# A change to a kernel

A Trainium2 kernel in raw Bass for eight cores. Each change is traced through the code before it is run; then its result is given, and at the end why.

## The inputs

From the reference program:

~~~python
D_MODEL = 1024
BATCH = 8
SEQ = 2048
DEPTH = 1
DEC_BATCH = 32
DEC_SEQ = 1
PAST_LEN = 16384
HEAD_DIM = 64
A_HEADS = 8
A_GROUPS = ((128, 1), (512, 4), (2048, 16))
A_WIDTH = A_HEADS * HEAD_DIM
B_HEADS = D_MODEL // HEAD_DIM
B_WIDTH = B_HEADS * HEAD_DIM
DECAY_LORA = 64
AAA_LORA = 64
GATE_LORA = 160
D_FF = -(-8 * D_MODEL // (3 * 256)) * 256
ROPE_THETA = 10000.0
NORM_EPS = 1e-6
GN_EPS = 64e-5
STREAM_BLOCK = 128
A_COLS = len(A_GROUPS) * 3 * A_WIDTH
SHIFT_COLS = 3 * B_WIDTH + DECAY_LORA + AAA_LORA + GATE_LORA
IN_COLS = A_COLS + SHIFT_COLS + 2 * D_MODEL
def setup_inputs(seed: int = 0) -> dict:
    key = jax.random.key(seed)
    ks = jax.random.split(key, 32)
    nrm = jax.random.normal
    buf_lens = [min(w, PAST_LEN) for (w, _) in A_GROUPS]
    return {
        'x_prompt': nrm(ks[0], (BATCH, SEQ, D_MODEL), jnp.float32),
        'x_sample': nrm(ks[1], (DEC_BATCH, DEC_SEQ, D_MODEL), jnp.float32),
        'cache_kv_g1': nrm(ks[2], (DEPTH, DEC_BATCH, buf_lens[0], 2, A_HEADS, HEAD_DIM), jnp.float32),
        'cache_kv_g2': nrm(ks[3], (DEPTH, DEC_BATCH, buf_lens[1], 2, A_HEADS, HEAD_DIM), jnp.float32),
        'cache_kv_g3': nrm(ks[4], (DEPTH, DEC_BATCH, buf_lens[2], 2, A_HEADS, HEAD_DIM), jnp.float32),
        'state_shift': nrm(ks[5], (DEPTH, DEC_BATCH, SHIFT_COLS), jnp.float32),
        'state_wkv': 0.3 * nrm(ks[6], (DEPTH, DEC_BATCH, B_HEADS, HEAD_DIM, HEAD_DIM), jnp.float32),
        'norm_mix': 1.0 + 0.05 * nrm(ks[7], (DEPTH, D_MODEL), jnp.float32),
        'w_in': nrm(ks[8], (DEPTH, D_MODEL, IN_COLS), jnp.float32) * D_MODEL ** -0.5,
        'mu_shift': jax.random.uniform(ks[9], (DEPTH, SHIFT_COLS), jnp.float32),
        'w0': -1.0 + 0.5 * nrm(ks[10], (DEPTH, B_WIDTH), jnp.float32),
        'w2': 0.5 * nrm(ks[11], (DEPTH, DECAY_LORA, B_WIDTH), jnp.float32) * DECAY_LORA ** -0.5,
        'a0': 0.1 * nrm(ks[12], (DEPTH, B_WIDTH), jnp.float32),
        'a2': 0.5 * nrm(ks[13], (DEPTH, AAA_LORA, B_WIDTH), jnp.float32) * AAA_LORA ** -0.5,
        'g2': nrm(ks[14], (DEPTH, GATE_LORA, B_WIDTH), jnp.float32) * GATE_LORA ** -0.5,
        'k_k': 0.85 + 0.05 * nrm(ks[15], (DEPTH, B_WIDTH), jnp.float32),
        'k_a': 1.0 + 0.05 * nrm(ks[16], (DEPTH, B_WIDTH), jnp.float32),
        'r_k': 0.1 * nrm(ks[17], (DEPTH, B_HEADS, HEAD_DIM), jnp.float32),
        'gn_w': 1.0 + 0.05 * nrm(ks[18], (DEPTH, B_WIDTH), jnp.float32),
        'gn_b': 0.02 * nrm(ks[19], (DEPTH, B_WIDTH), jnp.float32),
        'w_proj_a': nrm(ks[20], (DEPTH, A_WIDTH, D_MODEL), jnp.float32) * A_WIDTH ** -0.5,
        'w_proj_b': nrm(ks[21], (DEPTH, B_WIDTH, D_MODEL), jnp.float32) * B_WIDTH ** -0.5,
        'w_out': nrm(ks[22], (DEPTH, D_MODEL, D_MODEL), jnp.float32) * D_MODEL ** -0.5,
        'norm_ffn': 1.0 + 0.05 * nrm(ks[23], (DEPTH, D_MODEL), jnp.float32),
        'w_gate': nrm(ks[24], (DEPTH, D_MODEL, D_FF), jnp.float32) * D_MODEL ** -0.5,
        'w_up': nrm(ks[25], (DEPTH, D_MODEL, D_FF), jnp.float32) * D_MODEL ** -0.5,
        'w_down': nrm(ks[26], (DEPTH, D_FF, D_MODEL), jnp.float32) * D_FF ** -0.5,
        'norm_final': 1.0 + 0.05 * nrm(ks[27], (D_MODEL,), jnp.float32),
    }
~~~

## The kernel

This version passes the check below. Parts that the changes do not touch are left out, as marked.

~~~python
import numpy as np
from contextlib import ExitStack
import concourse.bass as bass
import concourse.mybir as mybir
from concourse.bass_utils import run_bass_kernel_spmd
F32 = mybir.dt.float32
BF16 = mybir.dt.bfloat16
ALU = mybir.AluOpType
AF = mybir.ActivationFunctionType
AX = mybir.AxisListType
D = 1024
T = 2048
NB = 16
NS = 4
A_COLS = 4608
SH = 3360
# ... lines 17 to 48 left out
    ss_, tt_ = np.arange(128)[:, None], np.arange(128)[None, :]
# ... lines 50 to 59 left out
        self.sem, self.n, self.new, self.at = sem, 0, {}, at
    def by(self, *key):
        self.n += 1
        self.new[key] = self.n
        return self.sem, 1
    def to(self, *key):
        return self.sem, self.at[key] if self.at else 1
def build(tables):
# ... lines 68 to 81 left out
    w_pa_d = din("w_proj_a", [512, D])
    w_pb_d = din("w_proj_b", [D, D])
# ... lines 84 to 119 left out
    w_in_v = w_in_d.rearrange("(kc p) c -> p kc c", p=128)
    counts = {}
    with ExitStack() as st:
        def sem(name):
            return st.enter_context(nc.semaphore(name))
# ... lines 125 to 128 left out
        def sb(stack, name, shape, dt):
            uid[0] += 1
            return stack.enter_context(nc.sbuf_tensor(f"t{uid[0]}_{name}", list(shape), dt))
        ps = st.enter_context(nc.psum_tensor("ps", [128, 4096], F32))
        pb = [ps[:, i * 512:(i + 1) * 512] for i in range(8)]
        pbh = [t_.bitcast(BF16) for t_ in pb]
        ident = sb(st, "ident", [128, 128], F32)
# ... lines 136 to 149 left out
            n.ss = sb(ph, tag + "ss", [128, 4 * (NB + 1)], F32)
# ... lines 151 to 320 left out
        def B_sync(s):
            s.dma_start(out=hT_d, in_=hT[:]).then_inc(d_spill, 16)
            for t in range(NQ + 5):
# ... lines 324 to 374 left out
                for b in ((2 * NB, t) if t == 2 * NB + 1 else (t,) if 2 * NB + 1 < t < NQ else ()):
                    if b >= 2 * NB + 3:
                        s.wait_ge(*BV.to("oq", b - 3))
                    tok = blk(b)[2]
# ... lines 379 to 537 left out
        def B_exp_act(a, b, u):
# ... lines 539 to 542 left out
            for hh in range(4):
                h = 4 * u + hh
                ins = a.activation(out=Pq[u][:, hh, c0:256], in_=pb[4 + 2 * u + hh % 2][:, hh // 2 * 256 + c0:hh // 2 * 256 + 256], func=AF.Exp, scale=0.125,
                                   bias=nm[b % 2][:, h:h + 1], accum_out=nr[b % 3][:, 0, 512 + h:513 + h])
# ... lines 547 to 597 left out
        def B_pool(p):
# ... lines 599 to 601 left out
            for t in range(NQ + 4):
# ... lines 603 to 620 left out
                if t == 2 * NB:
# ... lines 622 to 625 left out
                    for q in range(3):
                        src = A_COLS + q * 1024
# ... lines 628 to 787 left out
        NU, LAG_P, LAG_C, LAG_O = 32, 4, 5, 9
        DP, DV, DA, DG = count("DP"), count("DV"), count("DA"), count("DG")
        d_dc, d_dc2, d_dcp = sem("d_rwkv_const"), sem("d_rwkv_const2"), sem("d_rwkv_const_cast")
        d_hc, d_ob, d_wkvp = [sem(f"d_hchunk{i}") for i in range(2)], [sem(f"d_ob_out{i}") for i in range(2)], sem("d_wkvp_out")
# ... lines 792 to 796 left out
        cols8 = sb(dx, "cols8", [128, 5, 8], F32)
        gnc = sb(dx, "gnc", [128, 2, 8], F32)
        hw0, ha0, c2ka, hrk = [sb(dx, n_, [128, 8], F32) for n_ in ("hw0", "ha0", "c2ka", "hrk")]
# ... lines 800 to 802 left out
        bo2 = sb(dx, "bo2", [128, 2], F32)
        cen = sb(dx, "cen", [128, 128], F32)
# ... lines 805 to 809 left out
        with ExitStack() as ph2:
            AR = [sb(ph2, f"AR{i}", [128, 4, 2, 512], BF16) for i in range(3)]
            Bf = [sb(ph2, f"Bf{i}", [128, 4, 512], BF16) for i in range(2)]
            Kf = [sb(ph2, f"Kf{i}", [128, 4, 512], BF16) for i in range(2)]
            G1 = [sb(ph2, f"G1{i}", [128, 8, 2, 64], BF16) for i in range(2)]
# ... lines 815 to 818 left out
            rr, kq, kk, kk2, dec, al, kf = [sb(ph2, n_, [128, 512], F32) for n_ in ("rr", "kq", "kk", "kk2", "dec", "al", "kf")]
# ... lines 820 to 826 left out
            G2 = [sb(ph2, f"G2{i}", [128, 8, 2, 64], BF16) for i in range(2)]
            BK = [sb(ph2, f"BK{i}", [128, 2, 8, 64], BF16) for i in range(2)]
            Vt2 = [sb(ph2, f"Vt2{i}", [128, 8, 64], BF16) for i in range(2)]
# ... lines 830 to 833 left out
            Uu = [sb(ph2, f"Uu{i}", [128, 4, 64], BF16) for i in range(2)]
            Mst = sb(ph2, "Mst", [128, 4, 64], F32)
            Mtm = sb(ph2, "Mtm", [128, 4, 64], F32)
            M0 = [sb(ph2, f"M0{i}", [128, 4, 64], BF16) for i in range(4)]
            ysb = sb(ph2, "ysb", [128, 512], F32)
            yc = [sb(ph2, f"yc{i}", [128, 4, 512], F32) for i in range(2)]
            var = sb(ph2, "var", [128, 4, 8], F32)
            rstd = [sb(ph2, f"rstd{i}", [128, 4, 8], F32) for i in range(2)]
            bv = sb(ph2, "bv", [128, 512], F32)
            so = sb(ph2, "so", [128, 512], F32)
            ob = [Wr[:, 14592:15104], sb(ph2, "ob1", [128, 512], BF16)[:]]
        E0, E1, C0_, C1, C2 = 0, 1, 5, 6, 7
# ... lines 846 to 860 left out
        for e_ in range(NU):
            for lt_, _ in tiles_of(e_):
                first_tile[e_, lt_] = len(first_tile)
        order = list(first_tile)
        def D_pool(p):
            for dst, src in ((bonesb[:], bones_d), (eye2, i64x2_d), (maskG[:], maskG_d), (maskL[:], maskL_d)):
# ... lines 867 to 872 stand in the diff
                if i >= 2:
                    p.wait_ge(*DV.to("mix", *order[i - 2]))
                if n:
                    p.wait_ge(*DG.to("save", e - 4, lt))
# ... lines 877 to 882 stand in the diff
                if lt == 8 + a_:
                    cg = e // 4
                    b4 = "p (b t) -> p b t"
                    p.wait_ge(*DA.to("gam", e))
                    p.wait_ge(*DV.to("mix", e, 4 + a_))
                    p.tensor_tensor(out=AR[cg % 3][:, a_, 1, :].rearrange(b4, b=4), in0=rr[:].rearrange(b4, b=4), in1=gam[:, :, 1:129], op=ALU.mult).then_inc(*DG.by("R", e))
                    p.wait_ge(*DA.to("ginv", e))
                    p.wait_ge(*DV.to("k2", e))
                    p.tensor_tensor(out=Kf[cg % 2][:, a_, :], in0=kf[:], in1=dec[:], op=ALU.mult).then_inc(*DG.by("KT", e))
                if hh == 0 and n == 3 and lt == 8 + a_:
                    p.wait_ge(*DP.to("proj", e, lt))
                    for q in range(3):
                        src = A_COLS + q * 1024 + 512 + a_ * 128
                        p.dma_start(out=Ws[:, :, q * 512 + a_ * 128:q * 512 + (a_ + 1) * 128], in_=w_in_v[:, :, src:src + 128]).then_inc(d_ws[a_], 16)
            p.wait_ge(*DP.to("proj", NU - 1, 11))
# ... lines 898 to 909 stand in the diff
            p.wait_ge(d_dcp, 64)
        def D_sync(s):
            s.dma_start(out=hc[0][:], in_=hT_d[:, :, 0:512]).then_inc(d_hc[0], 16)
            for dst, src in ((mu_c[:], mu_c_d), (cols8[:], cols8_d), (w2a2[:], w2a2_d), (bo2[:], bo2_d)):
                s.dma_start(out=dst, in_=src).then_inc(d_dc, 16)
            for dst, src in ((cen[:], cen_d), (gnc[:], gnc_d), (g2a[:], g2_d[0:128, :]), (g2b[:], g2_d[128:160, :])):
                s.dma_start(out=dst, in_=src).then_inc(d_dc2, 16)
            for t in range(NU + LAG_O):
                hh, n, a_, cg = unit(t)
                if t % 4 == 0 and cg < 7:
                    if t:
                        s.wait_ge(*DP.to("proj", t - 1, 11))
                    k = (cg + 1) % 4
                    s.dma_start(out=hc[(cg + 1) % 2][:], in_=hT_d[:, :, k * 512:(k + 1) * 512]).then_inc(d_hc[(cg + 1) % 2], 16)
                if t < 16 and a_ == 0:
                    s.wait_ge(*DA.to("lw", t))
                    s.dma_start(out=lw_d[n], in_=lw[:]).then_inc(d_lwout, 16)
                if 16 <= t < NU and a_ == 1:
                    s.wait_ge(*DP.to("gate", 4 * (cg - 3) + 3))
# ... lines 929 to 937 stand in the diff
                    oh, on, oa, _ = unit(o)
                    s.wait_ge(*DV.to("ob", o))
                    s.dma_start(out=obT_d[:, 4 * oh + oa, on * 512:(on + 1) * 512], in_=ob[o % 2]).then_inc(d_ob[o % 2], 16)
                if t < 16 and a_ == 2:
                    s.wait_ge(*DV.to("xh", t))
                    s.dma_start(out=xg_d[n, 0:128, :], in_=xg[cg % 3][:]).then_inc(d_xgout, 16)
                    s.dma_start(out=xg_d[n, 128:160, :], in_=xh[cg % 3][:]).then_inc(d_xgout, 16)
                if 15 <= t < NU - 1 and a_ == 3:
                    s.wait_ge(*DP.to("al", t))
                    s.wait_ge(d_lwout, 64)
                    s.dma_start(out=lw[:], in_=lw_d[(t - 15) // 4]).then_inc(d_lwin, 16)
            s.wait_ge(d_ob[0], 16 * 16)
            s.wait_ge(d_ob[1], 16 * 16)
            s.wait_ge(d_wkvp, 32)
        def D_tensor(pe):
            def mm(out, lhsT, rhs, start=True, stop=True):
                return pe.matmul(out, lhsT=lhsT, rhs=rhs, start=start, stop=stop, skip_group_check=True)
            def hv(hp):
                return slice(hp * 64, (hp + 1) * 64)
            def proj(e, lt, bk):
                cg = e // 4
# ... lines 959 to 961 left out
            def grams(p, src, key):
                cg, q = p // 4, p % 4
                for j in range(2):
                    tok = slice(q * 128 + j * 64, q * 128 + j * 64 + 64)
# ... lines 966 to 969 left out
            def step(p, k):
                for g in range(8):
                    for hp in range(2):
                        lo = slice(0 if k < 5 else 1, 1 if k == 1 else 2)
                        ins = mm(S01[hv(hp), g, lo, :], Lt[hv(hp), g, :], NW[hv(hp), g, lo, :] if k > 1 else G1[p % 2][hv(hp), g, lo, :])
                ins.then_inc(*DP.by("NW", p, k))
                if k < 6:
                    for g in range(8):
                        for hp in range(2):
                            ins = mm(S2[hv(hp), g * 64:(g + 1) * 64], NW[hv(hp), g, 0, :] if k > 1 else G1[p % 2][hv(hp), g, 0, :], Lt[hv(hp), g, :])
                    ins.then_inc(*DP.by("L", p, k))
            def rhs_rows(c, j):
                cg, q, b_ = c // 4, c % 4, c % 2
                if j == 0:
                    pe.wait_ge(*DV.to("W", c, 5))
                tok = slice(q * 128 + j * 64, q * 128 + j * 64 + 64)
# ... lines 986 to 998 left out
            def solve_rows(c, j):
                pe.wait_ge(*DA.to("R", c, j))
                for a_ in range(4):
                    for hp in range(2):
                        ins = mm(pb[C0_][hv(hp), 256 + a_ * 64:256 + (a_ + 1) * 64], Wf[c % 2][hv(hp), j * 4 + a_, :], Rh[hv(hp), a_, :])
                ins.then_inc(*DP.by("U", c, j))
            def state(c, j):
                b_ = c % 2
                for a_ in range(4):
                    for hp in range(2):
                        mm(pb[C1][hv(hp), a_ * 64:(a_ + 1) * 64], BK[b_][hv(hp), 1, j * 4 + a_, :], Vt2[b_][hv(hp), j * 4 + a_, :], j == 0 and a_ == 0, False)
                pe.wait_ge(*DA.to("U", c, j))
                for a_ in range(4):
# ... lines 1012 to 1029 stand in the diff
                e, p, c, o = t, t - LAG_P, t - LAG_C, t - LAG_O
                if t == LAG_C:
                    pe.wait_ge(d_dc2, 64)
                isE, isP, isC, isO = e < NU, 0 <= p < NU, 0 <= c < NU, o >= 0
                hh, n, a_, cg = unit(e)
                oh, on, oa, og = unit(o)
                if isE:
                    if a_ == 0:
                        pe.wait_ge(d_hc[cg % 2], 16 * (cg // 2 + 1))
                    if n == 0:
                        if hh == 0 and a_ == 0:
                            pe.wait_ge(d_ws[4], 64)
                        elif hh:
                            pe.wait_ge(d_ws[a_], 48)
                    if n == 3:
# ... lines 1045 to 1051 stand in the diff
                        ins.then_inc(*DP.by("praw", e))
                    if a_ == 0 and hh == 0:
                        if e:
                            pe.wait_ge(*DV.to("A", e - 1))
                        proj(e, 12, E1)
                    if a_ == 2 and hh == 0:
                        pe.wait_ge(*DV.to("A", e - 1))
                        proj(e, 13, E1)
                        pe.wait_ge(*(DA.to("Vt2", p - 1) if p >= 1 else DA.to("al", e - 1)))
                        proj(e, 14, E0)
                        pe.wait_ge(*DV.to("mix", e, 14))
                    elif e:
                        pe.wait_ge(*(DA.to("Vt2", p - 1) if p >= 1 else DA.to("al", e - 1)))
                    proj(e, a_, E0)
                if isP:
                    if p % 4 == 0:
                        pe.wait_ge(*DV.to("A", p + 3))
                        pe.wait_ge(*DG.to("KT", p + 3))
                    if p:
                        pe.wait_ge(*DV.to("W", p - 1, 5))
                    grams(p, Bf, "G1")
                if isC:
                    if c:
                        pe.wait_ge(*DA.to("U", c - 1, 1))
# ... lines 1076 to 1082 stand in the diff
                        pe.wait_ge(*DV.to("ob", o - 1))
                    mm(pb[C2][:, :], bonesb[:], rk[og % 3][:, oa, :]).then_inc(*DP.by("bonus", o))
                if isE:
                    if a_ == 0 and hh == 0:
                        pe.wait_ge(*DV.to("mix", e, 12))
                    elif a_ == 2 and hh == 0:
                        pe.wait_ge(*DV.to("mix", e, 13))
# ... lines 1090 to 1092 left out
                if isC:
                    solve_rows(c, 0)
                if isP:
                    if p:
                        pe.wait_ge(*DA.to("L", p - 1, 5))
                    cp, q = p // 4, p % 4
                    for j in range(2):
                        tok = slice(q * 128 + j * 64, q * 128 + j * 64 + 64)
                        for ap in range(4):
                            for hp in range(2):
                                ins = mm(S2[hv(hp), (j * 4 + ap) * 64:(j * 4 + ap + 1) * 64], AR[cp % 3][hv(hp), ap, 0, tok], Bf[cp % 2][hv(hp), ap, tok])
                    ins.then_inc(*DP.by("L0", p))
                if isE:
                    pe.wait_ge(*DV.to("mix", e, a_))
# ... lines 1107 to 1113 stand in the diff
                if isP:
                    pe.wait_ge(*DV.to("G1", p))
# ... lines 1116 to 1126 stand in the diff
                        pe.wait_ge(d_lwin, 16 * (n + 1))
                    else:
                        pe.wait_ge(*DA.to("lw", e - a_))
                    ac = slice((4 * hh + a_) * 128, (4 * hh + a_ + 1) * 128)
                    mm(pb[E1][:, :], w2a2[0:64, ac], lw[0:64, :]).then_inc(*DP.by("dec", e))
                if isC:
                    rhs_rows(c, 1)
                if isP:
                    pe.wait_ge(*DV.to("G2", p))
                    pe.wait_ge(*DV.to("L0", p))
                    step(p, 1)
# ... lines 1138 to 1142 left out
                if isP:
# ... lines 1144 to 1148 left out
                    for s_, src in enumerate((Bf, Kf)):
                        for j in range(2):
                            tok = slice(q * 128 + j * 64, q * 128 + j * 64 + 64)
# ... lines 1152 to 1158 left out
                if isC:
                    state(c, 1)
                if isP:
                    if isE:
                        pe.wait_ge(*DA.to("al", e))
                    else:
                        pe.wait_ge(*DA.to("Vt2", p - 1))
                    vtt = pbh[E0].rearrange("p (g t) -> p g t", g=16)
                    for j in range(2):
                        tok = slice(q * 128 + j * 64, q * 128 + j * 64 + 64)
                        for ap in range(4):
# ... lines 1170 to 1175 stand in the diff
                        pe.wait_ge(d_xgin, 32 * (on + 1))
# ... lines 1177 to 1193 stand in the diff
                        pe.wait_ge(*DA.to("BK", p))
                    else:
                        pe.wait_ge(*DA.to("dec", e))
                    for b_ in range(4):
                        for hp in range(2):
# ... lines 1199 to 1237 stand in the diff
                isE, isP, isC = e < NU, 0 <= p < NU, 0 <= c < NU
                hh, n, a_, cg = unit(e)
                def shifted(lt):
                    i = first_tile[e, lt]
                    ct, bk = gct(hh, lt), dict(tiles_of(e))[lt]
                    a.wait_ge(*DP.to("proj", e, lt))
                    if i >= 2:
                        a.wait_ge(*DV.to("mix", *order[i - 2]))
                        a.wait_ge(*DG.to("save", *order[i - 2]))
                    a.activation(out=tmix[i % 2][0:wide(lt), 1:513], in_=pb[bk][0:wide(lt), :], func=AF.Identity, scale=mu_c[0:wide(lt), ct:ct + 1]).then_inc(*DA.by("tmix", e, lt))
                if isE:
# ... lines 1249 to 1269 left out
                if isC:
                    a.wait_ge(*DP.to("R", c, 0))
                    a.copy(out=Rh[:].rearrange("p a i -> p (a i)"), in_=pb[C0_][:, 0:256]).then_inc(*DA.by("R", c, 0))
                if isE:
                    shifted(4 + a_)
                if isC:
                    a.wait_ge(*DP.to("U", c, 0))
                    a.copy(out=Uu[0][:].rearrange("p a i -> p (a i)"), in_=pb[C0_][:, 256:512]).then_inc(*DA.by("U", c, 0))
                if isE:
                    shifted(8 + a_)
                    a.wait_ge(*DV.to("mix", e, 4 + a_))
                    if e:
# ... lines 1282 to 1287 stand in the diff
                        a.wait_ge(*DG.to("KT", e - 1))
                    a.activation(out=dec[:], in_=pb[E1][:, :], func=AF.Tanh, scale=0.5, bias=hw0[:, 4 * hh + a_:4 * hh + a_ + 1]).then_inc(*DA.by("dec", e))
                if isC:
                    a.wait_ge(*DP.to("R", c, 1))
                    a.copy(out=Rh[:].rearrange("p a i -> p (a i)"), in_=pb[C0_][:, 0:256]).then_inc(*DA.by("R", c, 1))
                if isP:
                    evac_NL(a, p, 1)
                if isE:
                    a.wait_ge(*DP.to("al", e))
# ... lines 1297 to 1302 stand in the diff
                if isP:
                    a.wait_ge(*DP.to("BK", p))
                    a.copy(out=BK[p % 2][:].rearrange("p s g t -> p (s g t)"), in_=pbh[E1]).then_inc(*DA.by("BK", p))
                if isE:
                    a.wait_ge(*DV.to("cs", e, 3))
                    d4 = dec[:].rearrange("p (b t) -> p b t", b=4)
                    a.activation(out=gam[:, :, 1:129], in_=d4, func=AF.Exp, scale=-C0D / 2).then_inc(*DA.by("gam", e))
                    a.activation(out=gC[cg % 3][:, a_, :], in_=d4[:, :, 127], func=AF.Exp, scale=-C0D / 2).then_inc(*DA.by("gC", e))
                if isP:
                    evac_NL(a, p, 2)
                    a.wait_ge(*DP.to("Vt2", p))
                    a.copy(out=Vt2[p % 2][:].rearrange("p g t -> p (g t)"), in_=pbh[E0][:, 0:512]).then_inc(*DA.by("Vt2", p))
                if isE:
                    a.wait_ge(*DA.to("gC", e))
                    a.activation(out=dec[:], in_=dec[:], func=AF.Exp, scale=C0D / 2, bias=cst[:, 0:1]).then_inc(*DA.by("ginv", e))
# ... lines 1318 to 1337 stand in the diff
        def evac_NL(a, p, k):
            if k < 5:
                a.wait_ge(*DP.to("L", p, k))
                a.copy(out=NW[:, :, 0, :], in_=S01[:, :, 0, :]).then_inc(*DA.by("N", p, k))
            else:
                a.wait_ge(*DP.to("L", p, k))
            a.copy(out=Lt[:].rearrange("p g t -> p (g t)"), in_=S2[:, :]).then_inc(*DA.by("L", p, k))
        def D_vector(v):
            def tt_(out, in0, in1, op=ALU.mult):
                return v.tensor_tensor(out=out, in0=in0, in1=in1, op=op)
            def settled(*key):
                v.wait_ge(*DV.to(*key))
# ... lines 1350 to 1357 left out
                v.tensor_scalar(out=dst, in0=src, scalar1=s1, scalar2=s2, op0=ALU.mult, op1=ALU.add).then_inc(*DV.by("col"))
# ... lines 1359 to 1364 left out
            for t in range(NU + LAG_O):
                e, p, c, o = t, t - LAG_P, t - LAG_C, t - LAG_O
                isE, isP, isC, isO = e < NU, 0 <= p < NU, 0 <= c < NU, o >= 0
                hh, n, a_, cg = unit(e)
                oh, on, oa, og = unit(o)
                if o == 0:
                    v.wait_ge(d_dc2, 64)
                def col(i):
                    return cols8[:, i, 4 * hh + a_:4 * hh + a_ + 1]
                def mix(lt, dst):
                    i = first_tile[e, lt]
                    w_, ct, bk = wide(lt), gct(hh, lt), dict(tiles_of(e))[lt]
# ... lines 1377 to 1382 stand in the diff
                    settled("Mzero", c)
                if isE:
                    if a_ == 0 and hh == 0:
                        if e:
                            v.wait_ge(*DP.to("al", e - 1))
                            v.wait_ge(d_lwout, 16 * n)
                        mix(12, lw[:])
                    if a_ == 2 and hh == 0:
                        if n == 3:
                            v.wait_ge(d_xgout, 96)
                        mix(13, xg[cg % 3][:])
# ... lines 1394 to 1397 left out
                if isP:
                    v.wait_ge(*DP.to("G1", p))
                    tt_(G1[p % 2][:], S01, maskG8).then_inc(*DV.by("G1", p))
                if isO:
                    v.wait_ge(*DP.to("bonus", o))
                    tt_(bv[:], pb[C2][:, :], Vf[og % 3][:, oa, :]).then_inc(*DV.by("bv", o))
                if isE:
                    mix(4 + a_, kq[:])
                if isP:
                    v.wait_ge(*DP.to("L0", p))
                    tt_(Lt[:], S2[:, :].rearrange("p (g t) -> p g t", g=8), maskL8).then_inc(*DV.by("L0", p))
                    settled("G1", p)
# ... lines 1410 to 1417 stand in the diff
                if isP:
# ... lines 1419 to 1436 stand in the diff
                    v.wait_ge(*DP.to("M", c, 1))
                    fl = "p a i -> p (a i)"
                    tt_(Mtm[:].rearrange(fl), pb[C1][:, 0:256], Mst[:].rearrange(fl), ALU.add).then_inc(*DV.by("Mtm", c))
                    settled("Mtm", c)
                    gcb = gC[c // 4 % 3][:, :, c % 4:c % 4 + 1].broadcast_to([128, 4, 64])
                    tt_(M0[2 * ((c + 1) % 2)][:], Mtm[:], gcb).then_inc(*DV.by("M0", c, 1))
                    tt_(Mst[:], Mtm[:], gcb).then_inc(*DV.by("Mst", c))
                if isP:
                    evac_W(v, p, 1)
                if isE:
                    v.wait_ge(*DP.to("ss", e))
                    v.tensor_scalar(out=dinv[:], in0=pb[C1][:, 256:264], scalar1=1e-24, scalar2=None, op0=ALU.max).then_inc(*DV.by("ssmax", e))
# ... lines 1449 to 1460 stand in the diff
                    if a_ == 2 and hh == 0:
# ... lines 1462 to 1473 stand in the diff
                    v.wait_ge(*DP.to("ss", e))
                    v.scalar_tensor_tensor(out=kk2[:].rearrange(v4_, b=4), in0=kk[:].rearrange(v4_, b=4), scalar=-1.0, in1=gam[:, :, 0:128], op0=ALU.mult, op1=ALU.mult).then_inc(*DV.by("A0", e))
                    v.wait_ge(*DP.to("D2", e))
                    settled("A0", e)
# ... lines 1478 to 1493 stand in the diff
            v.tensor_tensor(out=dst, in0=S01[:, :, 1, :], in1=NW[:, :, 1, :], op=ALU.add).then_inc(*DV.by("W", p, k))
        XP, XV, XA = count("XP"), count("XV"), count("XA")
        d_xin, d_xshift, d_xs, d_xsn = sem("d_x_in"), sem("d_shift_out"), sem("d_wkvs_out"), sem("d_wkvs_in")
        d_xr, d_xb = sem("d_xrows_out"), sem("d_xrows_in")
# ... lines 1498 to 1510 left out
        Wpb = actT[:, 0:4, :].rearrange("p a t -> p (a t)")[:, 0:8192].rearrange("p (k c) -> p k c", k=8)
        Wpa = actT[:, 4:6, :].rearrange("p a t -> p (a t)")[:, 0:4096].rearrange("p (k c) -> p k c", k=4)
        Wout = actT[:, 8:12, :].rearrange("p a t -> p (a t)")[:, 0:8192].rearrange("p (k c) -> p k c", k=8)
        XA_, XB_ = 6, 7
        with ExitStack() as ph:
            pad1 = sb(ph, "pad1", [128, 512], BF16)
            Wg = sb(ph, "Wg", [128, 8, 2048], BF16)
# ... lines 1518 to 1552 left out
        def X_tensor(pe, i):
            def mm(out, lhsT, rhs, start=True, stop=True):
                return pe.matmul(out, lhsT=lhsT, rhs=rhs, start=start, stop=stop, skip_group_check=True)
# ... lines 1556 to 1619 left out
        def X_vector(v, i):
            def tt_(out, in0, in1, op=ALU.mult):
                return v.tensor_tensor(out=out, in0=in0, in1=in1, op=op)
            def settled(*key):
                v.wait_ge(*XV.to(*key))
# ... lines 1625 to 1669 left out
                v.tensor_scalar(out=kax[:], in0=ps4(96), scalar1=1e-24, scalar2=None, op0=ALU.max).then_inc(*XV.by("ssmax"))
# ... lines 1671 to 1724 left out
        d_e1, d_e2, d_x1o = sem("d_E1_W"), sem("d_Wout"), [sem(f"d_x1_out{i}") for i in range(4)]
# ... lines 1726 to 1740 left out
        def E1_tensor(pe):
            pe.wait_ge(d_e1, 128)
            for ch in range(5):
                n_, _ = chunk(ch)
                s_ = ch % 2
# ... lines 1746 to 1800 left out
        def E2_sync(s):
            s.dma_start(out=nF.g_bc[:], in_=norm_ffn_d.partition_broadcast(128)).then_inc(nF.d_g, 16)
            for i in range(NB + 3):
                if i <= NB:
                    src = x_d[i * 128:(i + 1) * 128, :] if i < NB else xs_d
# ... lines 1806 to 1835 left out
        def add_proj(v, n, i):
            v.wait_ge(n.d_x[i % n.nx], 16 * (i // n.nx + 1))
            for hf in range(2):
                cols = slice(hf * 512, (hf + 1) * 512)
# ... lines 1840 to 1890 left out
        def E4_sync(s):
            for i in range(NB + 2):
# ... lines 1893 to 1895 left out
                if i:
                    k = i - 1
                    dst, rows = (y_d[k * 128:(k + 1) * 128, :], 128) if k < NB else (ys_d, NS)
# ... lines 1899 to 2002 left out
def kernel(**inputs):
# ... lines 2004 to 2035 left out
    R = res.results
# ... lines 2037 to 2043 left out
    wkvp = np.stack([np.asarray(R[c]["wkv_p"]) for c in range(8)], 0).reshape(1, 8, 16, 64, 64).astype(np.float32)
# ... lines 2045 to 2048 left out
~~~

## The check

Each version is built for the chip and then run in the instruction-level simulator with its race detector on. The run must end, and the outputs must be finite and agree with the reference within bounds. A version can fail by a data race, a semaphore race, a deadlock, NaN or inf, wrong values, a read of memory that it has not written, or a refusal by the build. The simulator fills memory that was never written with NaN and refuses most reads of bytes that still belong to an earlier tile.

## Change 1, to the kernel above

~~~diff
--- before.py
+++ after.py
@@ -867,6 +867,11 @@
                 p.dma_start(out=dst, in_=src).then_inc(d_dcp, 16)
             p.memset(carry[:], 0.0).then_inc(*DG.by("carry0"))
             p.wait_ge(*DG.to("carry0"))
+            def normed(o):
+                oa, og = o % 4, o // 4
+                v4 = yc[og % 2][:, :, oa * 128:(oa + 1) * 128].rearrange("p b (h i) -> p b h i", h=2)
+                p.wait_ge(*DV.to("rstd", og))
+                p.tensor_tensor(out=v4, in0=v4, in1=rstd[og % 2][:, :, 2 * oa:2 * oa + 2].unsqueeze(3).broadcast_to([128, 4, 2, 64]), op=ALU.mult).then_inc(*DG.by("yn", o))
             for i, (e, lt) in enumerate(order):
                 hh, n, a_, _ = unit(e)
                 w_ = wide(lt)
@@ -877,6 +882,8 @@
                     p.tensor_copy(out=tmix[i % 2][0:w_, 0:1], in_=carry[0:w_, lt:lt + 1]).then_inc(*DG.by("restore", e, lt))
                 else:
                     p.memset(tmix[i % 2][0:w_, 0:1], 0.0).then_inc(*DG.by("restore", e, lt))
+                if lt == 4 + a_ and e >= LAG_O:
+                    normed(e - LAG_O)
                 p.wait_ge(*DA.to("tmix", e, lt))
                 p.wait_ge(*DG.to("restore", e, lt))
                 p.tensor_copy(out=carry[0:w_, lt:lt + 1], in_=tmix[i % 2][0:w_, 512:513]).then_inc(*DG.by("save", e, lt))
@@ -898,12 +905,15 @@
             p.wait_ge(*DP.to("D2", NU - 1))
             p.wait_ge(*DV.to("A", NU - 1))
             p.wait_ge(*DG.to("KT", NU - 1))
-            for q in range(2):
-                cols = slice(q * 512, (q + 1) * 512)
-                p.dma_start(out=Wpa[:, :, cols], in_=w_pa_d.rearrange("(kc p) c -> p kc c", p=128)[:, :, cols]).then_inc(d_e1, 16)
-                p.dma_start(out=Wpb[:, :, cols], in_=w_pb_d.rearrange("(kc p) c -> p kc c", p=128)[:, :, cols]).then_inc(d_e1, 16)
-            for q in range(4):
-                p.dma_start(out=Wg[:, :, q * 512:(q + 1) * 512], in_=w_in_v[:, :, A_COLS + SH + q * 512:A_COLS + SH + (q + 1) * 512]).then_inc(d_e1, 16)
+            for i, o in enumerate(range(NU - LAG_O, NU)):
+                normed(o)
+                if i < 4:
+                    cols = slice(i // 2 * 512, (i // 2 + 1) * 512)
+                    dst, src = ((Wpa, w_pa_d), (Wpb, w_pb_d))[i % 2]
+                    p.dma_start(out=dst[:, :, cols], in_=src.rearrange("(kc p) c -> p kc c", p=128)[:, :, cols]).then_inc(d_e1, 16)
+                elif i < 8:
+                    cols = slice((i - 4) * 512, (i - 3) * 512)
+                    p.dma_start(out=Wg[:, :, cols], in_=w_in_v[:, :, A_COLS + SH + (i - 4) * 512:A_COLS + SH + (i - 3) * 512]).then_inc(d_e1, 16)
             for i in range(4):
                 p.wait_ge(d_ws[i], 48)
             p.wait_ge(d_ws[4], 64)
@@ -929,9 +939,9 @@
                     s.wait_ge(d_xgout, 128)
                     s.dma_start(out=xg[cg % 3][:], in_=xg_d[n, 0:128, :]).then_inc(d_xgin, 16)
                     s.dma_start(out=xh[cg % 3][:], in_=xg_d[n, 128:160, :]).then_inc(d_xgin, 16)
-                if t >= LAG_C and (t - LAG_C) % 16 == 15:
-                    s.wait_ge(*DV.to("wkvp", t - LAG_C))
-                    h0 = (t - LAG_C) // 16 * 8
+                if t > LAG_C and (t - LAG_C) % 16 == 0:
+                    s.wait_ge(*DV.to("wkvp", t - LAG_C - 1))
+                    h0 = (t - LAG_C - 1) // 16 * 8
                     s.dma_start(out=wkv_p_d[h0:h0 + 8].rearrange("h i j -> i h j"), in_=ysb[0:64, :].rearrange("p (h j) -> p h j", h=8)).then_inc(d_wkvp, 16)
                 if t >= LAG_O:
                     o = t - LAG_O
@@ -1012,18 +1022,18 @@
                     for hp in range(2):
                         ins = mm(pb[C1][hv(hp), a_ * 64:(a_ + 1) * 64], BK[b_][hv(hp), 0, j * 4 + a_, :], Uu[j][hv(hp), a_, :], False, a_ == 3)
                 ins.then_inc(*DP.by("M", c, j))
-            def outputs(c):
+            def outputs(c, s_):
                 cg, q, b_ = c // 4, c % 4, c % 2
-                for j in range(2):
-                    tok = slice(q * 128 + j * 64, q * 128 + j * 64 + 64)
-                    for a_ in range(4):
-                        for k in range(3):
-                            for hp in range(2):
-                                lhsT, rhs = ((M0[2 * (c % 2) + j][hv(hp), a_, :], AR[cg % 3][hv(hp), a_, 1, tok]),
-                                             (Uu[j][hv(hp), a_, :], G1[b_][hv(hp), j * 4 + a_, 1, :]),
-                                             (Vt2[b_][hv(hp), j * 4 + a_, :], G2[b_][hv(hp), j * 4 + a_, 1, :]))[k]
-                                ins = mm(pb[C2][hv(hp), a_ * 128 + j * 64:a_ * 128 + j * 64 + 64], lhsT, rhs, k == 0, k == 2)
-                ins.then_inc(*DP.by("y", c))
+                for a_ in range(4):
+                    for k in range(3):
+                        for hp in range(2):
+                            j = hp ^ s_
+                            tok = slice(q * 128 + j * 64, q * 128 + j * 64 + 64)
+                            lhsT, rhs = ((AR[cg % 3][hv(hp), a_, 1, tok], M0[2 * (c % 2) + j][hv(hp), a_, :]),
+                                         (G1[b_][hv(hp), j * 4 + a_, 1, :], Uu[j][hv(hp), a_, :]),
+                                         (G2[b_][hv(hp), j * 4 + a_, 1, :], Vt2[b_][hv(hp), j * 4 + a_, :]))[k]
+                            ins = mm(pb[C2][hv(j), a_ * 128 + hp * 64:a_ * 128 + hp * 64 + 64], lhsT, rhs, k == 0, k == 2)
+                ins.then_inc(*DP.by("y", c, s_))
             pe.wait_ge(d_dc, 64)
             pe.wait_ge(d_dcp, 64)
             for t in range(NU + LAG_O):
@@ -1045,7 +1055,7 @@
                         lts = [a_, 4 + a_, 8 + a_] + ([12, 13, 14] if hh == 0 and a_ == 0 else [])
                         if a_:
                             pe.wait_ge(*DA.to("praw", e - 1, 4 if e == 13 else 2))
-                        pe.wait_ge(*DV.to("var", c - 1))
+                        pe.wait_ge(*DV.to("ssmax", e - 1))
                         for i, lt in enumerate(lts):
                             for kc in range(8):
                                 ins = mm(pb[C1][0:wide(lt), 272 + 8 * i:280 + 8 * i], Ws[:, kc, lt * 128:lt * 128 + wide(lt)], hx[:, kc, :], kc == 0, kc == 7)
@@ -1076,7 +1086,7 @@
                     rhs_rows(c, 0)
                 if isO:
                     if c - 1 < NU:
-                        pe.wait_ge(*DA.to("yc", c - 1))
+                        pe.wait_ge(*DV.to("yc", c - 1))
                         if c % 16 == 0:
                             pe.wait_ge(*DV.to("wkvp", c - 1))
                     else:
@@ -1107,7 +1117,7 @@
                     proj(e, 8 + a_, E0)
                 if isC:
                     if c:
-                        pe.wait_ge(*DV.to("var", c - 1))
+                        pe.wait_ge(*(DV.to("ssmax", t - 1) if t <= NU else DV.to("Mtm", c - 1)))
                     if isE and n == 3:
                         pe.wait_ge(*DA.to("praw", e, 4 if e == 12 else 2))
                     state(c, 0)
@@ -1116,11 +1126,10 @@
                     grams(p, Kf, "G2")
                 if isO:
                     pe.wait_ge(*DV.to("bv", o))
-                    pe.wait_ge(*DV.to("rstd", og))
+                    pe.wait_ge(*DG.to("yn", o))
                     for b_ in range(4):
-                        for hp in range(2):
-                            ins = mm(pb[C2][hv(hp), b_ * 128:(b_ + 1) * 128], rstd[og % 2][:, b_, 2 * oa + hp:2 * oa + hp + 1].broadcast_to([128, 64]), ident[:])
-                    ins.then_inc(*DP.by("rbc", o))
+                        ins = pe.transpose(pb[C2][:, b_ * 128:(b_ + 1) * 128], yc[og % 2][:, b_, oa * 128:(oa + 1) * 128], ident[:])
+                    ins.then_inc(*DP.by("yT", o))
                 if isE:
                     pe.wait_ge(*DV.to("mix", e, 4 + a_))
                     if hh:
@@ -1170,6 +1179,17 @@
                             for hp in range(2):
                                 ins = pe.transpose(vtt[hv(hp), j * 4 + ap, :], Vf[cp % 3][hv(hp), ap, tok], identb[hv(hp), hv(hp)])
                     ins.then_inc(*DP.by("Vt2", p))
+                if isE:
+                    pe.wait_ge(*DA.to("kk2", e))
+                    if isC:
+                        pe.wait_ge(*DV.to("Mtm", c))
+                    for b_ in range(4):
+                        ins = mm(pb[C1][:, 256 + 2 * b_:258 + 2 * b_], kk2[:, b_ * 128:(b_ + 1) * 128], bo2[:])
+                    ins.then_inc(*DP.by("ss", e))
+                if isP:
+                    pe.wait_ge(*DV.to("W", p, 1))
+                    pe.wait_ge(*DA.to("L", p, 2))
+                    step(p, 3)
                 if isO:
                     pe.wait_ge(*DV.to("so", o))
                     if oh:
@@ -1177,17 +1197,16 @@
                     oc = slice((4 * oh + oa) * 128, (4 * oh + oa + 1) * 128)
                     mm(pb[C2][:, :], g2a[:, oc], xg[og % 3][:], True, False)
                     mm(pb[C2][:, :], g2b[:, oc], xh[og % 3][:], False, True).then_inc(*DP.by("gate", o))
-                if isE:
-                    pe.wait_ge(*DA.to("kk2", e))
-                    if isC:
-                        pe.wait_ge(*DV.to("Mtm", c))
-                    for b_ in range(4):
-                        ins = mm(pb[C1][:, 256 + 2 * b_:258 + 2 * b_], kk2[:, b_ * 128:(b_ + 1) * 128], bo2[:])
-                    ins.then_inc(*DP.by("ss", e))
-                if isP:
-                    pe.wait_ge(*DV.to("W", p, 1))
-                    pe.wait_ge(*DA.to("L", p, 2))
-                    step(p, 3)
+                if isP:
+                    pe.wait_ge(*DV.to("W", p, 2))
+                    pe.wait_ge(*DA.to("L", p, 3))
+                    step(p, 4)
+                if isC:
+                    if isO:
+                        pe.wait_ge(*DV.to("ob", o))
+                    elif c:
+                        pe.wait_ge(*DV.to("yc", c - 1))
+                    outputs(c, 0)
                 if isE:
                     pe.wait_ge(*DV.to("D2", e))
                     if isP:
@@ -1199,39 +1218,22 @@
                             ins = mm(pb[E1][hv(hp), b_ * 128:(b_ + 1) * 128], dinv[:, 2 * b_ + hp:2 * b_ + hp + 1].broadcast_to([128, 64]), ident[:])
                     ins.then_inc(*DP.by("D2", e))
                 if isP:
-                    pe.wait_ge(*DV.to("W", p, 2))
-                    pe.wait_ge(*DA.to("L", p, 3))
-                    step(p, 4)
-                if isC:
-                    if isO:
-                        pe.wait_ge(*DV.to("ob", o))
-                    elif c:
-                        pe.wait_ge(*DA.to("yc", c - 1))
-                    outputs(c)
-                if isP:
                     pe.wait_ge(*DV.to("W", p, 3))
                     pe.wait_ge(*DA.to("L", p, 4))
                     step(p, 5)
                 if isC:
-                    pe.wait_ge(*DA.to("y", c))
-                    mm(pb[C2][:, :], cen[:], ysb[:]).then_inc(*DP.by("yc", c))
+                    pe.wait_ge(*DP.to("y", c, 0))
+                    outputs(c, 1)
                 if isP:
                     pe.wait_ge(*DV.to("W", p, 4))
                     pe.wait_ge(*DA.to("L", p, 5))
                     step(p, 6)
-                if isC:
-                    pe.wait_ge(*DA.to("ysq", c))
-                    if c:
-                        pe.wait_ge(*DV.to("var", c - 1))
+                if isC and c % 16 == 15:
+                    pe.wait_ge(*DV.to("Mst", c))
+                    pe.wait_ge(*DV.to("yc", c))
                     for ap in range(4):
-                        ins = mm(pb[C1][:, 264 + 2 * ap:266 + 2 * ap], ysb[:, ap * 128:(ap + 1) * 128], bo2[:])
-                    ins.then_inc(*DP.by("var", c))
-                    if c % 16 == 15:
-                        pe.wait_ge(*DV.to("Mst", c))
-                        pe.wait_ge(*DA.to("yc", c))
-                        for ap in range(4):
-                            ins = pe.transpose(pb[C2][0:64, ap * 128:(ap + 1) * 128], Mst[:, ap, :], ident[:])
-                        ins.then_inc(*DP.by("wkvp", c))
+                        ins = pe.transpose(pb[C2][0:64, ap * 128:(ap + 1) * 128], Mst[:, ap, :], ident[:])
+                    ins.then_inc(*DP.by("wkvp", c))
         def D_scalar(a):
             for t in range(NU + LAG_O):
                 e, p, c = t, t - LAG_P, t - LAG_C
@@ -1282,6 +1284,7 @@
                         a.wait_ge(*DP.to("ss", e - 1))
                         a.wait_ge(*DV.to("A", e - 1))
                     a.activation(out=kk2[:], in_=kq[:], func=AF.Square, scale=cols8[:, 2, 4 * hh + a_:4 * hh + a_ + 1]).then_inc(*DA.by("kk2", e))
+                    a.activation(out=kk[:], in_=kq[:], func=AF.Copy, scale=cols8[:, 2, 4 * hh + a_:4 * hh + a_ + 1]).then_inc(*DA.by("kk", e))
                     a.wait_ge(*DP.to("dec", e))
                     if e:
                         a.wait_ge(*DV.to("BT", e - 1))
@@ -1297,6 +1300,8 @@
                     if e:
                         a.wait_ge(*DV.to("BT", e - 1))
                     a.activation(out=al[:], in_=pb[E0][:, :], func=AF.Tanh, scale=0.5, bias=ha0[:, 4 * hh + a_:4 * hh + a_ + 1]).then_inc(*DA.by("al", e))
+                    a.wait_ge(*DA.to("al", e))
+                    a.activation(out=kf[:], in_=al[:], func=AF.Identity, scale=cols8[:, 3, 4 * hh + a_:4 * hh + a_ + 1], bias=c2ka[:, 4 * hh + a_:4 * hh + a_ + 1]).then_inc(*DA.by("kf", e))
                 if isC:
                     a.wait_ge(*DP.to("U", c, 1))
                     a.copy(out=Uu[1][:].rearrange("p a i -> p (a i)"), in_=pb[C0_][:, 256:512]).then_inc(*DA.by("U", c, 1))
@@ -1318,20 +1323,14 @@
                 if isP:
                     evac_NL(a, p, 3)
                     evac_NL(a, p, 4)
+                if isP:
+                    evac_NL(a, p, 5)
                 if isC:
-                    a.wait_ge(*DP.to("y", c))
+                    q, cc = c % 4, c // 4
+                    a.wait_ge(*DV.to("yc", c))
                     if c == 16:
                         a.wait_ge(d_wkvp, 16)
-                    a.copy(out=ysb[:], in_=pb[C2][:, :]).then_inc(*DA.by("y", c))
-                if isP:
-                    evac_NL(a, p, 5)
-                if isC:
-                    a.wait_ge(*DP.to("yc", c))
-                    a.activation(out=ysb[:], in_=pb[C2][:, :], func=AF.Square, scale=0.125).then_inc(*DA.by("ysq", c))
-                    q, cc = c % 4, c // 4
-                    if c >= 8 and q == 0:
-                        a.wait_ge(*DV.to("so", c - 5))
-                    a.copy(out=yc[cc % 2][:, :, q * 128:(q + 1) * 128], in_=pb[C2][:, :].rearrange("p (a t) -> p a t", a=4)).then_inc(*DA.by("yc", c))
+                    a.activation(out=ysb[:], in_=yc[cc % 2][:, q, :], func=AF.Square, scale=0.125).then_inc(*DA.by("ysq", c))
                     if q == 3:
                         a.wait_ge(*DV.to("var", c))
                         a.activation(out=rstd[cc % 2][:], in_=var[:], func=AF.Sqrt, bias=cst[:, 1:2]).then_inc(*DA.by("std", cc))
@@ -1377,6 +1376,16 @@
                     v.wait_ge(*DA.to("tmix", e, lt))
                     v.wait_ge(*DG.to("restore", e, lt))
                     v.scalar_tensor_tensor(out=dst, in0=pb[bk][0:w_, :], scalar=omm_c[0:w_, ct:ct + 1], in1=tmix[i % 2][0:w_, 0:512], op0=ALU.mult, op1=ALU.add).then_inc(*DV.by("mix", e, lt))
+                if 0 <= c - 1 < NU:
+                    v.wait_ge(*DA.to("ysq", c - 1))
+                    v.tensor_reduce(out=var[:, (c - 1) % 4, :], in_=ysb[:].rearrange("p (h i) -> p h i", h=8), axis=AX.X, op=ALU.add).then_inc(*DV.by("var", c - 1))
+                    if c % 4 == 0:
+                        v.wait_ge(*DA.to("std", c // 4 - 1))
+                        v.reciprocal(out=rstd[(c // 4 - 1) % 2][:], in_=rstd[(c // 4 - 1) % 2][:]).then_inc(*DV.by("rstd", c // 4 - 1))
+                    if c % 16 == 0:
+                        v.wait_ge(*DP.to("wkvp", c - 1))
+                        settled("var", c - 1)
+                        v.tensor_copy(out=ysb[0:64, :], in_=pb[C2][0:64, :]).then_inc(*DV.by("wkvp", c - 1))
                 if isC and c % 16 == 0:
                     v.memset(Mst[:], 0.0).then_inc(*DV.by("Mst0", c))
                     v.memset(M0[2 * (c % 2)][:], 0.0).then_inc(*DV.by("Mzero", c))
@@ -1410,8 +1419,6 @@
                     tt_(NW[:, :, 1, :], G1[p % 2][:, :, 0, :], eye8, ALU.add).then_inc(*DV.by("W", p, 0))
                 if isE:
                     mix(8 + a_, Vf[cg % 3][:, a_, :])
-                    settled("mix", e, 4 + a_)
-                    v.tensor_scalar(out=kk[:], in0=kq[:], scalar1=col(2), scalar2=None, op0=ALU.mult).then_inc(*DV.by("kk", e))
                 if isC:
                     v.wait_ge(*DP.to("M", c, 0))
                     tt_(M0[2 * (c % 2) + 1][:].rearrange("p a i -> p (a i)"), pb[C1][:, 0:256], Mst[:].rearrange("p a i -> p (a i)"), ALU.add).then_inc(*DV.by("M0", c, 0))
@@ -1419,18 +1426,16 @@
                     v.wait_ge(*DP.to("G2", p))
                     tt_(G2[p % 2][:], S01, maskG8).then_inc(*DV.by("G2", p))
                 if isO:
-                    v.wait_ge(*DP.to("rbc", o))
-                    v.scalar_tensor_tensor(out=so[:], in0=yc[og % 2][:, oa, :], scalar=gnc[:, 0, 4 * oh + oa:4 * oh + oa + 1], in1=pb[C2][:, :], op0=ALU.mult, op1=ALU.mult).then_inc(*DV.by("so", o))
-                    settled("so", o)
-                    v.scalar_tensor_tensor(out=so[:], in0=so[:], scalar=gnc[:, 1, 4 * oh + oa:4 * oh + oa + 1], in1=bv[:], op0=ALU.add, op1=ALU.add).then_inc(*DV.by("sb", o))
+                    v.wait_ge(*DP.to("yT", o))
+                    settled("bv", o)
+                    v.scalar_tensor_tensor(out=so[:], in0=pb[C2][:, :], scalar=gnc[:, 0, 4 * oh + oa:4 * oh + oa + 1], in1=bv[:], op0=ALU.mult, op1=ALU.add).then_inc(*DV.by("so", o))
                 if isE:
                     v.wait_ge(*DA.to("dec", e))
                     for b_ in range(4):
                         blk = slice(b_ * 128, (b_ + 1) * 128)
                         v.tensor_tensor_scan(out=dec[:, blk], data0=cst[:, 3:4].broadcast_to([128, 128]), data1=dec[:, blk], initial=0.0, op0=ALU.add, op1=ALU.add).then_inc(*DV.by("cs", e, b_))
-                    v.wait_ge(*DA.to("al", e))
-                    v.tensor_scalar(out=kf[:], in0=al[:], scalar1=col(3), scalar2=c2ka[:, 4 * hh + a_:4 * hh + a_ + 1], op0=ALU.mult, op1=ALU.add).then_inc(*DV.by("kf", e))
-                    settled("kf", e)
+                    v.wait_ge(*DA.to("kf", e))
+                    settled("mix", e, 4 + a_)
                     tt_(kf[:], kq[:], kf[:]).then_inc(*DV.by("k2", e))
                     settled("k2", e)
                 if isC:
@@ -1449,12 +1454,6 @@
                     settled("ssmax", e)
                     v.reciprocal(out=dinv[:], in_=dinv[:]).then_inc(*DV.by("D2", e))
                     v.scalar_tensor_tensor(out=rk[cg % 3][:, a_, :], in0=rr[:], scalar=hrk[:, 4 * hh + a_:4 * hh + a_ + 1], in1=kf[:], op0=ALU.mult, op1=ALU.mult).then_inc(*DV.by("rk", e))
-                if isO:
-                    v.wait_ge(*DP.to("gate", o))
-                    if o >= 2:
-                        v.wait_ge(d_ob[o % 2], 16 * (o // 2))
-                    settled("sb", o)
-                    tt_(ob[o % 2], so[:], pb[C2][:, :]).then_inc(*DV.by("ob", o))
                 if isP:
                     evac_W(v, p, 2)
                 if isE:
@@ -1462,12 +1461,19 @@
                         v.wait_ge(*DA.to("xh", e))
                         v.tensor_scalar(out=xg[cg % 3][:], in0=xg[cg % 3][:], scalar1=0.5, scalar2=0.5, op0=ALU.mult, op1=ALU.add).then_inc(*DV.by("xg", e))
                         v.tensor_scalar(out=xh[cg % 3][:], in0=xh[cg % 3][:], scalar1=0.5, scalar2=0.5, op0=ALU.mult, op1=ALU.add).then_inc(*DV.by("xh", e))
+                    v.wait_ge(*DA.to("kk", e))
                     v.scalar_tensor_tensor(out=al[:], in0=al[:], scalar=1.0, in1=kk[:], op0=ALU.add, op1=ALU.mult).then_inc(*DV.by("B0", e))
                     v.wait_ge(*DA.to("gam", e))
                     v4_ = "p (b t) -> p b t"
                     v.wait_ge(*DA.to("ginv", e))
                     settled("B0", e)
                     tt_(Bf[cg % 2][:, a_, :], al[:], dec[:]).then_inc(*DV.by("BT", e))
+                if isO:
+                    v.wait_ge(*DP.to("gate", o))
+                    if o >= 2:
+                        v.wait_ge(d_ob[o % 2], 16 * (o // 2))
+                    settled("so", o)
+                    v.scalar_tensor_tensor(out=ob[o % 2], in0=so[:], scalar=gnc[:, 1, 4 * oh + oa:4 * oh + oa + 1], in1=pb[C2][:, :], op0=ALU.add, op1=ALU.mult).then_inc(*DV.by("ob", o))
                 if isP:
                     evac_W(v, p, 3)
                 if isE:
@@ -1478,16 +1484,17 @@
                     tt_(AR[cg % 3][:, a_, 0, :], kk2[:], pb[E1][:, :]).then_inc(*DV.by("A", e))
                 if isP:
                     evac_W(v, p, 4)
+                if isC:
+                    cc, q = c // 4, c % 4
+                    y8 = pb[C2][:, :].rearrange("p (h i) -> p h i", h=8)
+                    v.wait_ge(*DP.to("y", c, 1))
+                    v.tensor_reduce(out=var[:, q, :], in_=y8, axis=AX.X, op=ALU.add).then_inc(*DV.by("ym", c))
+                    settled("ym", c)
+                    if c >= 8 and q == 0:
+                        v.wait_ge(*DP.to("yT", c - 5))
+                    v.scalar_tensor_tensor(out=yc[cc % 2][:, q, :].rearrange("p (h i) -> p h i", h=8), in0=var[:, q, :].unsqueeze(2).broadcast_to([128, 8, 64]), scalar=-1.0 / 64, in1=y8, op0=ALU.mult, op1=ALU.add).then_inc(*DV.by("yc", c))
+                if isP:
                     evac_W(v, p, 5)
-                if isC:
-                    v.wait_ge(*DP.to("var", c))
-                    v.tensor_copy(out=var[:, c % 4, :], in_=pb[C1][:, 264:272]).then_inc(*DV.by("var", c))
-                    if c % 4 == 3:
-                        v.wait_ge(*DA.to("std", c // 4))
-                        v.reciprocal(out=rstd[c // 4 % 2][:], in_=rstd[c // 4 % 2][:]).then_inc(*DV.by("rstd", c // 4))
-                    if c % 16 == 15:
-                        v.wait_ge(*DP.to("wkvp", c))
-                        v.tensor_copy(out=ysb[0:64, :], in_=pb[C2][0:64, :]).then_inc(*DV.by("wkvp", c))
         def evac_W(v, p, k):
             v.wait_ge(*(DA.to("N", p, k + 1) if k < 4 else DP.to("NW", p, k + 1)))
             dst = NW[:, :, 1, :] if k < 5 else Wf[p % 2][:]
~~~

### Trace

1. Hunks in order.
- Pool: `normed(o)` multiplies `yc[og%2]` in place by `rstd[og%2]`, key DG "yn". It runs at `lt == 4 + a_` for e >= 9, then nine times in the tail beside the eight `d_e1` DMAs.
- Sync: the wkvp store moves one trip later.
- PE: `outputs(c, s_)` has token-major results in bank 7 (C2). praw and `state` get new C1 waits. Transposes "yT" replace "rbc". ss and step 3 move before gate. D2 moves after `outputs(c,0)`. The cen and var matmuls go.
- ACT: new `kk` (Copy) and `kf` (Identity). The y and yc copies go, and `ysq` reads `yc`.
- Vector: var, rstd and wkvp move to the start of the next trip. kk and kf go. `so` and `ob` are regrouped. ym and yc are added.

2. Algebra of `outputs`. The output is `[tok, i]`: AR `[k,tok]` against M0 `[k,i]`, G1 `[s,t]` against Uu `[s,i]`, and G2 against Vt2. Rows are `hv(j)`, tokens of half j. Columns are `a_*128+hp*64`, which is head 2a+hp. `y8` is therefore 8 heads of 64 per token. `yc = -sum/64 + y`. Square with scale 0.125, summed over 64, gives the variance. `yc[:, q, :]` is `[token, channel]`, and transposing `yc[:, b_, oa*128:...]` gives 128 channels by 128 tokens at column `b_*128`, the layout `bv` and the gate use. `(so + gn_b) * gate` with `so = y*gn_w + bv` equals the old formula.

3. Row tiles and bits in C2. In pass 0, hp 0 uses rows 0-63 into partitions 0-63, and hp 1 uses 64-127 into 64-127. Pass 1 crosses them: hp 0 into 64-127, hp 1 into 0-63. The Trainium skill's PSUM page warns that different row tiles in one bank and quadrant collide. Can pass 1 meet pass 0? `pe.wait_ge(*DP.to("y", c, 0))` separates them, and inside a pass each quadrant has one row tile. The start at k=0 clears the bank's bits in its own quadrants, but each (a_, hp) group finishes its three matmuls before the next start there, and clearing leaves data. Closed.

4. C2 through trip t=21 (c=16, o=12). Bonus waits `DV yc(15)` and `DV wkvp(15)`. yT waits bv(12). Gate waits so(12), which reads yT. `outputs(16,0)` waits ob(12), and yc(16) waits y(16,1). In trip 20 the wkvp transposes wait yc(15), and vector copies them at the start of trip 21. For c=0..3 there is no o, and yc(c-1) is waited. At t=37 c-1=31, so yc(31) and wkvp(31) are waited; from t=38, ob(o-1). ACT no longer touches C2. Closed.

5. C1. Remaining readers are M0(c,0), Mtm, ssmax and ACT praw. Does dropping var(c-1) leave a read open? In vector order, ssmax follows Mtm in a trip. praw and `state` wait ssmax of the previous trip for t <= 32, and Mtm(c-1) after that, when no ss exists. For c=0, t=5: PE already waited `DV D2(4)`, which is later than ssmax(4). ss waits Mtm(c). The praw read wait before `state` stays. Closed.

6. Cycle test, trip t with all stages.
- PE: yT, state(1), Vt2, ss, step 3, gate, step 4, outputs 0, D2, step 5, outputs 1, step 6.
- Vector: so, k2, Mtm, W1, ssmax, D2, rk, W2, BT, ob, W3, A, W4, yc, W5.
- ACT: al, kf, U1, BK, gam, evac 2, Vt2, ginv, evac 3, 4, 5, ysq, std.
- W2 needs step 3, ahead of gate. ob needs gate. Step 4 needs W2, ahead of ob. outputs 0 needs ob, then A needs D2 after it. W3 needs step 4. Step 5 needs W3. W4 needs step 5. yc needs outputs 1, before step 6. Step 6 needs W4 and evac 5, which needs only step 5. No back edge.

7. The late var. ACT at c=3 (t=8) stops on `DV var(3)`, which vector issues at the start of trip 9. Can vector get there? Its last wait of trip 8 is W5, needing step 6, which needs evac 5, ahead of ysq on ACT. Then ysq(3), var(3), std(0), rstd(0) follow without PE. At c=16 the wkvp wait needs PE's end of trip 20 (Mst, yc), independent of ACT's std. Closed.

8. `normed`. At e=9, o=0: waits rstd(0), made at c=4, t=9. Generally o=4og gives c=4og+4 and `c//4-1 = og`. Is yc complete and are its ysq reads done? rstd comes after var(4og+3), which waited ysq, and after the four yc increments. yT waits yn(o). Reuse: yc(8), t=13, waits `DP yT(3)`, the last reader of slot 0. std(2) writes rstd[0] after var(11), later than yc(8), hence after yn(3). The tail covers o=23..31: yn(23) is needed by PE only in trip 32, while the tail's D2(31) wait needs trip 31 and yn(22), which is in the loop. rstd(7) comes at t=37, the trip of o=28. Closed.

9. `d_e1`: i=0..3 gives Wpa and Wpb in both halves, i=4..7 four Wg quarters; 8*16=128 as `E1_tensor` waits. Every DMA is issued no earlier than before, behind the same waits. The address overlay is in lines left out, but the diff allocates nothing.

10. `var` and `ysb`. ym(4) overwrites `var[:,0]` after vector waited std(0) in the same trip. ysq(c) writes `ysb` after yc(c), which follows var(c-1) on vector's counter. The wkvp copy settles var(15) first. ysq(16) waits `d_wkvp` 16, issued by sync at t=21. Sync's earlier wait in that trip is gate(11), of t=20. h0 is 15//16*8=0, then 31//16*8=8, at t=21 and t=37, below 41. Closed.

11. `kk` and `kf`. kk(e) overwrites after `DV A(e-1)`, past B0 and A0 reads. The kq rewrite at e+1 comes after vector's `DA kk(e)` wait, covering ACT's reads. kf(e) overwrites after the KT(e-1) and BT(e-1) waits, and rk precedes BT. kf waits its own `DA al`. Vector waits kf before rewriting al at B0. `settled("mix", e, 4 + a_)` now precedes k2, the first remaining vector reader of kq. Copy takes only a `[128,1]` scale, an operand the ScalarE page allows, and default bias.

12. Operand slots after removing ACT's y waits. Uu and Vt2 rewrites in trip t+1 follow ACT's `DV yc(c)`, hence y(c,1). G1 and G2 rewrites follow vector's wait on y(c,1). The Mst memset at c=16 follows vector's wkvp wait. Closed.

13. Legality. `normed` has three free dims, two SBUF fp32 inputs and no PSUM on Pool. The yc op has one PSUM tensor and one broadcast SBUF tensor. fp32 transposes keep fp32. Uses of removed keys in left-out lines cannot be seen; every printed use has been replaced.

14. Weighing: no fault was found. The riskiest access is the crossed row tiles of `outputs(c, 1)` in C2, closed by the wait on y(c,0); next is Pool's in-place write of `yc`, closed by rstd and by yT(c-5). The forecast is a pass, with some doubt over the left-out lines and builder rules for the new forms.

Verdict before the run: it passes the check (chance of passing: 83 in 100).

### Result

The version passed the check. It also gave the right result on a Trainium2 chip.

## Why change 1 passed

A near version failed with a data race:

~~~text
PsumBankConflict: PSUM bank conflict (core 0): PE WRITE(ps) and the earlier PE WRITE(ps) both use PSUM bank 7, partitions 64-95, and nothing orders them: the earlier instruction is PE instruction #4477 and engine PE is only synchronized with PE instructions through #4431. PSUM collision: two Tensor Engine matmuls from different row tiles (stationary operands at SBUF partitions 64 and 0, tiling mode 64x64) write the same PSUM bank quadrant (partitions 64-127 and 64-127) without ordering. The PE array runs different row tiles of one tiling mode concurrently; on trn2 this is NRT error 1004 (PSUM_COLLISION) at 4 or more fp32 columns per matmul and silently wrong sums at 1-2 columns.
[cut]
~~~

From that version to this one (the hunks that bear on the fault; one other is left out):

~~~diff
--- before.py
+++ after.py
@@ -1023,17 +1023,16 @@
                         ins = mm(pb[C1][hv(hp), a_ * 64:(a_ + 1) * 64], BK[b_][hv(hp), 0, j * 4 + a_, :], Uu[j][hv(hp), a_, :], False, a_ == 3)
                 ins.then_inc(*DP.by("M", c, j))
-            def outputs(c):
+            def outputs(c, s_):
                 cg, q, b_ = c // 4, c % 4, c % 2
                 for a_ in range(4):
-                    for s_ in range(2):
-                        for k in range(3):
-                            for hp in range(2):
-                                j = hp ^ s_
-                                tok = slice(q * 128 + j * 64, q * 128 + j * 64 + 64)
-                                lhsT, rhs = ((AR[cg % 3][hv(hp), a_, 1, tok], M0[2 * (c % 2) + j][hv(hp), a_, :]),
-                                             (G1[b_][hv(hp), j * 4 + a_, 1, :], Uu[j][hv(hp), a_, :]),
-                                             (G2[b_][hv(hp), j * 4 + a_, 1, :], Vt2[b_][hv(hp), j * 4 + a_, :]))[k]
-                                ins = mm(pb[C2][hv(j), a_ * 128 + hp * 64:a_ * 128 + hp * 64 + 64], lhsT, rhs, k == 0, k == 2)
-                ins.then_inc(*DP.by("y", c))
+                    for k in range(3):
+                        for hp in range(2):
+                            j = hp ^ s_
+                            tok = slice(q * 128 + j * 64, q * 128 + j * 64 + 64)
+                            lhsT, rhs = ((AR[cg % 3][hv(hp), a_, 1, tok], M0[2 * (c % 2) + j][hv(hp), a_, :]),
+                                         (G1[b_][hv(hp), j * 4 + a_, 1, :], Uu[j][hv(hp), a_, :]),
+                                         (G2[b_][hv(hp), j * 4 + a_, 1, :], Vt2[b_][hv(hp), j * 4 + a_, :]))[k]
+                            ins = mm(pb[C2][hv(j), a_ * 128 + hp * 64:a_ * 128 + hp * 64 + 64], lhsT, rhs, k == 0, k == 2)
+                ins.then_inc(*DP.by("y", c, s_))
             pe.wait_ge(d_dc, 64)
             pe.wait_ge(d_dcp, 64)
@@ -1203,4 +1202,10 @@
                     pe.wait_ge(*DA.to("L", p, 3))
                     step(p, 4)
+                if isC:
+                    if isO:
+                        pe.wait_ge(*DV.to("ob", o))
+                    elif c:
+                        pe.wait_ge(*DV.to("yc", c - 1))
+                    outputs(c, 0)
                 if isE:
                     pe.wait_ge(*DV.to("D2", e))
@@ -1218,9 +1223,6 @@
                     step(p, 5)
                 if isC:
-                    if isO:
-                        pe.wait_ge(*DV.to("ob", o))
-                    elif c:
-                        pe.wait_ge(*DV.to("yc", c - 1))
-                    outputs(c)
+                    pe.wait_ge(*DP.to("y", c, 0))
+                    outputs(c, 1)
                 if isP:
                     pe.wait_ge(*DV.to("W", p, 4))
~~~

The riskiest point is bank 7, `pb[C2]`, in the token-major `outputs`. Each matmul reads row tile `hv(hp)` and writes partitions `hv(j)` with `j = hp ^ s_`. With `s_` 0, rows 0-63 write partitions 0-63 and rows 64-127 write 64-127; with `s_` 1 they cross. Within one pass each partition half therefore has a single row tile. Between the passes, `pe.wait_ge(*DP.to("y", c, 0))` makes the second pass wait for the last matmul of the first.

The PSUM page gives the rule: different row tiles may not write one bank and quadrant at the same time, and software must order them.

The near version had `for s_ in range(2):` inside `for a_ in range(4):` with no wait between. Its message names two PE writes to bank 7 from stationary partitions 64 and 0, both on partitions 64-127. That fits rows 64-127 at `s_` 0 beside rows 0-63 at `s_` 1. The passing version moves `s_` out, increments `y` per pass and waits. The old `outputs` wrote `hv(hp)` from rows `hv(hp)`, so no row tile ever crossed.

The trace in hindsight. Step 3 decided it: it asked whether pass 1 can meet pass 0 and closed that with the wait on `y(c,0)`. Step 5's "Remaining readers are M0(c,0), Mtm, ssmax and ACT praw" agrees with the printed code, though ACT's praw read itself is in left-out lines and shows only through the waits on `DA.to("praw", ...)`; `ssmax` follows `Mtm` in vector's order. Step 6's chain recounts correctly: `W2`, step 4, outputs 0, D2, step 5, outputs 1, step 6. In step 9, 8 DMAs of 16 give 128. Step 9's overlay and step 13's removed keys rested on left-out lines; the pass settles both for the simulator, and the chip gave the right result as well.

To carry over. When a change lets matmuls from different 64-row tiles of one tiling mode write the same PSUM bank and partitions, check that a completion wait or an explicit drain separates the tiles, because program order on the PE queue does not.
